# A change to a kernel

A Trainium2 kernel in raw Bass. Each change is traced through the code before it is run; then its result is given, and at the end why.

## The inputs

From the reference program:

~~~python
D_MODEL = 2048
BATCH = 1
SEQ = 256
DEPTH = 1
GRID_W = 64
N_MIXERS = 3
NORM_EPS = 1e-6
NEG_INF = -1e30
DA_HEADS = 8
DA_HEAD_DIM = 128
DA_WIDTH = DA_HEADS * 2 * DA_HEAD_DIM
DA_Q_BLOCK = 128
GLA_HEADS = 4
GLA_KEY_DIM = D_MODEL // 2
GLA_VAL_DIM = D_MODEL
GLA_DK = GLA_KEY_DIM // GLA_HEADS
GLA_DV = GLA_VAL_DIM // GLA_HEADS
GLA_GATE_RANK = 16
GLA_TAU = 16.0
GLA_CHUNK = 64
NA_HEADS = 64
NA_HEAD_DIM = 32
NA_WIDTH = NA_HEADS * NA_HEAD_DIM
NA_ROWS = 8
NA_COLS = 16
MOE_GROUPS = 4
MOE_EXPERTS_PER_GROUP = 8
MOE_EXPERTS = MOE_GROUPS * MOE_EXPERTS_PER_GROUP
MOE_TOP_K = 2
MOE_D_FF = 512
MOE_BLOCK = 128
kernel_name = "hybrid_diffattn_gla_natten_hmoe_encoder"
~~~

The reference program's inputs, by name, type and shape:

~~~text
x: float32 [1, 256, 2048]
c: float32 [1, 2048]
ada_w: float32 [1, 2048, 12288]
ada_b: float32 [1, 12288]
norm1_g: float32 [1, 2048]
norm2_g: float32 [1, 2048]
router_g_w: float32 [1, 2048, 4]
router_g_b: float32 [1, 4]
router_e_w: float32 [1, 2048, 32]
router_e_b: float32 [1, 32]
moe_w_gu: float32 [1, 32, 2048, 1024]
moe_w_d: float32 [1, 32, 512, 2048]
da_w_in: float32 [1, 2048, 6144]
da_w_out: float32 [1, 2048, 2048]
da_lam_q1: float32 [1, 128]
da_lam_k1: float32 [1, 128]
da_lam_q2: float32 [1, 128]
da_lam_k2: float32 [1, 128]
da_subln_g: float32 [1, 256]
gla_w_in: float32 [0, 2048, 6176]
gla_gate_w2_f: float32 [0, 16, 1024]
gla_gate_b_f: float32 [0, 1024]
gla_gate_w2_b: float32 [0, 16, 1024]
gla_gate_b_b: float32 [0, 1024]
gla_norm_g: float32 [0, 512]
gla_w_out: float32 [0, 2048, 2048]
na_w_in: float32 [0, 2048, 6144]
na_rpb: float32 [0, 64, 15, 31]
na_w_out: float32 [0, 2048, 2048]
final_g: float32 [2048]
~~~

## The kernel

This version passes the check below. Parts that the changes do not touch are left out, as marked.

~~~python
import math
from contextlib import ExitStack
import concourse.bass as bass
from concourse import mybir
P = 128
T = 256
TT = T // P
D = 2048
KT = D // P
HEADS, HD = 8, 128
VD = 2 * HD
EXPERTS, GROUPS, PER_GROUP = 32, 4, 8
# ... lines 13 to 22 left out
RING = 6
CH = 4096
OUT_CH = 8
QKV_CH = 3 * HEADS
MOE_CH0 = QKV_CH + OUT_CH
# ... lines 28 to 33 left out
        self.engine, self.sem, self.base, self.n = engine, sem, 0, 0
    def link(self, ins):
        self.n += 1
        ins.then_inc(self.sem, 1)
        self.engine.wait_ge(self.sem, self.base + self.n)
    def start_loop(self, turn, per_turn):
        self.before, self.per_turn = self.base + self.n, per_turn
# ... lines 41 to 44 left out
def encoder_layer(nc, x, c, ada_w, ada_b, norm1_g, norm2_g, router_g_w, router_g_b, router_e_w, router_e_b,
# ... lines 46 to 51 left out
    with ctx:
        def sb(name, shape, dt=f32):
            return ctx.enter_context(nc.sbuf_tensor(name, shape, dt))
        def sem(name):
            return ctx.enter_context(nc.semaphore(name))
        ring = sb("ring", [P, RING, CH])
# ... lines 58 to 60 left out
        arena = sb("arena", [P, 6656])
# ... lines 62 to 64 left out
        before = sb("before", [P, P])
# ... lines 66 to 77 left out
        attn_t = region_a[:].rearrange("p (k t) -> p k t", k=KT)
        y_acc = x_tok
        h_t = region_b[:].rearrange("p (k t) -> p k t", k=KT)
        x_res = region_b[:].rearrange("p (a d) -> p a d", a=TT)
# ... lines 82 to 88 left out
        gate1 = ada_ring[:, 2, :]
# ... lines 90 to 99 left out
        v_tok = carve(2048, 2, TT, VD)
# ... lines 101 to 103 left out
        o_norm = carve(5120, TT, VD)
# ... lines 105 to 112 left out
        a11, a12 = attn_t[:, 0:8, 0:P], attn_t[:, 8:16, 0:P]
        a21, a22 = attn_t[:, 0:8, P:T], attn_t[:, 8:16, P:T]
        s1, s2, s3, s4 = (carve(1024 * i, 8, P) for i in range(4))
        kept_p1, kept_u2, kept_p5, kept_p4 = carve(4096, VD), carve(4352, VD), carve(5120, VD), carve(6144, VD)
# ... lines 117 to 123 left out
        y_tmp = carve(5504, TT, T)
# ... lines 125 to 140 left out
        psum = ctx.enter_context(nc.psum_tensor("psum", [P, 8, 512], f32))
        B_Q, B_K, B_V, B_S, B_AT, B_O, B_MOD = 0, 1, 2, 3, 5, 6, 7
        EARLY = ((0, 0), (0, 1), (1, 2), (0, 2), (1, 0), (1, 1))
        FIRST_WIDE, WIDE = 8, 8
        STEPS = ((0, 2), (2, 4), (4, 8), (8, 12), (12, 16))
        SHIFTED = (1, 2, 4, 6, 8)
        HALF_CH = CH // 2
        EARLY_BANK = (B_Q, B_K, B_S + 1, B_V, B_AT, B_O)
        B_LOGIT = 2
# ... lines 150 to 160 stand in the diff
        QUAD_B, N2_QUAD = 2 * KT, 4 * KT
        SH1, SC1, G1, SH2, SC2, G2 = (KT * i for i in range(6))
        ssq, rstd = stat[:, 0:2], stat[:, 2:4]
        neg_max = stat[:, 4:8].rearrange("p (a b) -> p a b", a=2)
        den = stat[:, 8:12].rearrange("p (a b) -> p a b", a=2)
        rden = stat[:, 12:16].rearrange("p (a b) -> p a b", a=2)
        neg_lam = stat[:, 16:17]
# ... lines 168 to 171 left out
        w_loaded = [sem(f"w_loaded{i}") for i in range(RING)]
        spare_loaded = [sem(f"spare_loaded{i}") for i in range(len(SPARE))]
        half_loaded = sem("half_loaded")
        w_used = sem("w_used")
# ... lines 176 to 195 left out
        a1_ready, h_ready = sem("a1_ready"), sem("h_ready")
        qkv_ready = sem("qkv_ready")
        s_done, s_read, max_ready, e_done, a_ready = map(sem, ("s_done", "s_read", "max_ready", "e_done", "a_ready"))
        at_done, at_copied, o_done, o_squared, o_mean, o_root, o_rstd, o_normed, ot_done, ot_copied = map(
            sem, ("at_done", "at_copied", "o_done", "o_squared", "o_mean", "o_root", "o_rstd", "o_normed",
                  "ot_done", "ot_copied"))
        last_d, last_o, part_squared, part_gained, scaled = map(
# ... lines 203 to 209 stand in the diff
        x1_mean, x1_root = sem("x1_mean"), sem("x1_root")
        x1_transposed, x1_copied, logits_added, router_scaled, bias_parted, bias_spread, y_started = map(
            sem, ("x1_transposed", "x1_copied", "logits_added", "router_scaled", "bias_parted", "bias_spread",
                  "y_started"))
        shifted, route_exp, assigned, ranked, tables_ready = map(
            sem, ("shifted", "route_exp", "assigned", "ranked", "tables_ready"))
        selw_ready, counted = sem("selw_ready"), sem("counted")
# ... lines 217 to 234 left out
        def early_cols(j):
            return slice(D * j, D * j + 2 * VD)
        def pair_cols(j):
            return slice(2 * VD + D * j, 4 * VD + D * j)
# ... lines 239 to 244 left out
        def whole_loads(n):
            return n // RING + 1 - (2 if n % RING < 3 else 1)
        def slot16(s):
            return ring[:, s, :].rearrange("p (k n) -> p k n", k=KT)
        def moe_at(m, j):
            skipped = sum(sp < (m, j) for sp in SPARE) if isinstance(m, int) else len(SPARE)
            return MOE_CH0 + j - skipped
        def moe_slot(m, j):
            return moe_at(m, j) % RING
        def moe_loads(m, j):
            return m + whole_loads(moe_at(m, j))
        def slot_free(m, j):
            if not isinstance(m, int):
                return m * RING + (MOE_CH0 + j - RING + 1)
            last = moe_at(m, j) + RING * (m - 1)
            read = {RING * i + moe_at(i, k): MOE_CH0 + RING * i + k + 1
                    for i in range(m + 1) for k in range(RING) if (i, k) not in SPARE}
# ... lines 262 to 283 left out
        def by_feature(row):
            return row.rearrange("p (q kk) -> p kk q", kk=RUN)
# ... lines 286 to 289 left out
        def tile_columns(n):
            return slice(4 * FIRST_WIDE + 8 * n, 4 * FIRST_WIDE + 8 * n + 8)
        def out_chunk(row, ch):
            return by_tile(row[:, 512 * (ch // 2):512 * (ch // 2 + 1)])[:, :, 64 * (ch % 2):64 * (ch % 2) + 64]
        block = ctx.enter_context(nc.Block())
        @block.sync
        def _(sp):
            sp.dma_start(x_tok, x[0].rearrange("(a p) d -> p a d", p=P)).then_inc(x_loaded, 16)
            def load_head(h, par):
                for j in range(3):
                    sp.wait_ge(w_used, h * 3 + (j - RING + 1))
                    sp.dma_start(slot16(3 * par + j), w_in[:, :, bass.ds(h * VD + D * j, VD)])\
                        .then_inc(w_loaded[3 * par + j], 16)
# ... lines 303 to 341 left out
            sp.wait_ge(w_used, 1)
# ... lines 343 to 346 left out
            sp.wait_ge(w_used, 3)
            load_early(3)
            for j in range(3):
                sp.wait_ge(part_done, 8 + 2 * j)
                sp.dma_start(half_slot(3 + j, 1), w_in[:, 12:16, pair_cols(j)]).then_inc(w_loaded[3 + j], 16)
# ... lines 352 to 365 left out
            for ch in range(OUT_CH):
                n = QKV_CH + ch
                sp.wait_ge(w_used, n - RING + 1)
                sp.dma_start(slot16(n % RING), w_out[:, :, VD * ch:VD * (ch + 1)]).then_inc(w_loaded[n % RING], 16)
# ... lines 370 to 377 left out
            def load_item(m, e, parts=range(RING), first=0):
                gu, dn = w_gu(e), w_d(e)
                for turn, j in enumerate(parts, first):
                    if isinstance(m, int) and (m, j) in SPARE:
                        continue
                    sp.wait_ge(w_used, slot_free(m, turn))
                    s = moe_slot(m, turn)
                    if isinstance(m, int) and (m, j) == HALF_SPARE:
                        sp.dma_start(ring[:, s, D:].rearrange("p (j x) -> p j x", j=1),
                                     gu[:, j:j + 1, D:]).then_inc(w_loaded[s], 16)
                    elif j < 4:
                        sp.dma_start(ring[:, s, :].rearrange("p (j x) -> p j x", j=1),
                                     gu[:, j:j + 1, :]).then_inc(w_loaded[s], 16)
                    else:
# ... lines 392 to 398 stand in the diff
            sp.wait_ge(w_used, MOE_CH0)
            load_spare(sp, 2)
            sp.wait_ge(logits_added, OUT_CH)
            sp.dma_start(half_home.rearrange("p (j x) -> p j x", j=1),
                         w_gu(HALF_SPARE[0])[:, HALF_SPARE[1]:HALF_SPARE[1] + 1, 0:D]).then_inc(half_loaded, 16)
            load_item(1, 1)
            load_item(2, 2)
# ... lines 406 to 423 left out
            for q in range(4):
                sp.wait_ge(w_used, slot_free(m, SECOND_DOWN + q // 2))
# ... lines 426 to 428 left out
            def store(a, lo, hi):
                sp.dma_start(out[0, P * a:P * (a + 1), lo:hi], x_res[:, a, lo:hi]).then_inc(stored, 16)
# ... lines 431 to 440 left out
        def _(gp):
# ... lines 442 to 466 left out
            gp.wait_ge(w_used, MOE_CH0 + RING + 1)
# ... lines 468 to 477 left out
            for q in range(3):
                cols = slice(512 * q, 512 * (q + 1))
                gp.wait_ge(y_added, extra_groups * 8 + (8 * (MAIN - 1) + TT * q + TT))
                nc.gpsimd.tensor_tensor(x_res[:, :, cols], y_acc[:, :, cols],
                                        final_gain[:, cols].unsqueeze(1).to_broadcast([P, TT, 512]), ALU.mult)\
                    .then_inc(part_gained, 1)
        @block.tensor
        def _(pe):
            mm = nc.tensor.matmul
            pe.wait_ge(vecs_loaded, 176)
            pe.wait_ge(consts_ready, 4)
            nc.tensor.transpose(psum[:, B_MOD, 0:54], raw_vecs[0:54, :], ident[0:54, 0:54])\
                .then_inc(vecs_transposed, 1)
            nc.tensor.transpose(psum[:, B_MOD, 128:160], raw_adab[0:32, :], ident[0:32, 0:32])
            for kk in range(RUN):
                last = nc.tensor.transpose(psum[:, B_MOD, 256 + 32 * kk:276 + 32 * kk],
# ... lines 494 to 496 left out
            mm(psum[:, B_O, 0:2], ones[:], lam_tmp[:, 0:2], start=True, stop=True).then_inc(lam_summed, 1)
            def sum_into(par, src):
                for j in range(4):
                    last = mm(psum[:, B_MOD, 4 * par + j:4 * par + j + 1], src[:, P * j:P * (j + 1)], ones[:, 0:1],
# ... lines 501 to 509 left out
            def sum_rows(n):
                pe.wait_ge(ada_used, FIRST_WIDE * ADA_CH + 8 * n + 8)
                pe.wait_ge(mod_ready, FIRST_WIDE + 2 * n)
                for q in range(4):
                    j, kk = q // 2, 2 * (q % 2)
                    last = mm(psum[32 * q:32 * q + 32, B_MOD, 0:2 * P].rearrange("p (kk f) -> p kk f", kk=2), ones[:, 0:32],
# ... lines 516 to 518 left out
            def turn_rows(n):
                pe.wait_ge(rows_kept, n + 1)
                for i in range(2):
                    last = nc.tensor.transpose(psum[:, B_MOD, 2 * P + P * i:2 * P + P * (i + 1)],
# ... lines 523 to 530 left out
            for _ in range(WARM_X):
                mm(psum[:, B_GU, 0:T], ident[:], x_tok[:, 0, 0:T], start=True, stop=True)
            for r in range(8):
# ... lines 534 to 537 left out
                for k in (2 * r, 2 * r + 1):
                    for a in range(TT):
                        at = (k % 2) * T + a * P
                        last = mm(psum[:, r % 4, at:at + P], x_tok[:, a, P * k:P * (k + 1)], rstd_diag[:, a, :],
                                  start=True, stop=True)
                last.then_inc(x_transposed, 1)
            for _ in range(WARM_H):
                mm(psum[:, B_GU, 0:T], ident[:], x_tok[:, 0, 0:T], start=True, stop=True)
            sum_mod(0, 0)
            def scores(h, par):
# ... lines 548 to 555 left out
                for a in range(TT):
                    if h:
                        pe.wait_ge(s_read, h * 2 + (a - 1))
                    for i in range(2):
                        last = mm(psum[:, B_S + a, T * i:T * (i + 1)], q_t[:, par, i, P * a:P * (a + 1)],
                                  k_t[:, par, i, :], start=True, stop=True)
                    last.then_inc(s_done, 1)
            def transpose_probs(h):
# ... lines 564 to 567 left out
                for a in range(TT):
                    pe.wait_ge(a_ready, h * 2 + (a + 1))
                    for kk in range(TT):
                        at = (TT * a + kk) * P
                        last = nc.tensor.transpose(psum[:, B_AT, at:at + P], prob[:, a, 0, P * kk:P * (kk + 1)],
                                                   ident[:])
                last.then_inc(at_done, 1)
            def attend(h, par):
# ... lines 576 to 580 left out
                for a in range(TT):
                    for kk in range(TT):
                        last = mm(psum[:, B_O, VD * a:VD * (a + 1)], prob_t[:, a, kk, :], v_tok[:, par, kk, :],
                                  start=kk == 0, stop=kk == TT - 1)
                last.then_inc(o_done, 1)
            def transpose_out(h):
                for a in range(TT):
                    pe.wait_ge(o_normed, h * 2 + (a + 1))
                    for half in range(2):
                        at = half * T + a * P
                        last = nc.tensor.transpose(psum[:, B_AT, at:at + P], o_norm[:, a, P * half:P * (half + 1)],
# ... lines 592 to 598 left out
            def qk_product(h, par, j, between=None):
                s = 3 * par + j
                pe.wait_ge(w_loaded[s], w_turn(h, par))
                bank_free(h, j)
                for i in range(2):
                    if i and between:
                        between()
                    for k in range(KT):
                        last = mm(psum[:, B_Q + j, T * i:T * (i + 1)], slot16(s)[:, k, P * i:P * (i + 1)],
                                  h_t[:, k, :], start=k == 0, stop=k == KT - 1)
                last.then_inc(w_used, 1)
            def v_product(h, par):
                s = 3 * par + 2
                pe.wait_ge(w_loaded[s], w_turn(h, par))
                bank_free(h, 2)
                for a in range(TT):
                    for k in range(KT):
                        last = mm(psum[:, B_V, VD * a:VD * (a + 1)], h_t[:, k, P * a:P * (a + 1)],
                                  slot16(s)[:, k, :], start=k == 0, stop=k == KT - 1)
                last.then_inc(w_used, 1)
# ... lines 619 to 631 left out
            def product(bank, j, w, kk, k, i, a, **flags):
                h = h_t[:, k, :]
                if j == 2:
                    lhs, rhs = h[:, P * a:P * (a + 1)], w[:, kk, VD * i:VD * (i + 1)]
                else:
                    lhs, rhs = w[:, kk, VD * i + P * a:VD * i + P * (a + 1)], h
                return mm(psum[:, bank, T * a:T * (a + 1)], lhs, rhs, **flags)
# ... lines 639 to 653 left out
            def pair_part(q, u):
# ... lines 655 to 658 left out
                for a in range(2):
                    for kk in range(4):
                        last = product(B_S, j, half_slot(3 + j, q % 2), kk, 4 * q + kk, i, a, start=kk == 0, stop=kk == 3)
                last.then_inc(part_done, 1)
            def rest_product(h, j, between=None):
                if h == 2:
                    pe.wait_ge(w_loaded[3 + j], 16)
# ... lines 666 to 674 left out
                last.then_inc(rest_done if h == 2 else w_used, 1)
# ... lines 676 to 680 left out
            for n in range(6):
                last = early_part(n, 1)
                if n == 5:
                    last.then_inc(w_used, 1)
                pair_part(0, n)
            sum_both(2)
            for n in range(6):
                last = early_part(n, 2)
                if n == 5:
                    last.then_inc(w_used, 2)
                    sum_both(4)
                pair_part(1, n)
            for n in range(6):
                last = early_part(n, 3)
                if n == 5:
                    last.then_inc(w_used, 3)
# ... lines 697 to 702 left out
            early_part(5, 4).then_inc(w_used, 3)
# ... lines 704 to 718 left out
            attend(2, 0)
            scores(3, 1)
            head(4, 0, (lambda: sum_rows(1), lambda: turn_rows(1), lambda: sum_rows(2)), between=lambda: transpose_out(2))
            head(5, 1, (lambda: turn_rows(2), lambda: sum_rows(3), lambda: turn_rows(3)))
            head(6, 0, (lambda: sum_rows(4), lambda: turn_rows(4), lambda: sum_rows(5)))
            head(7, 1, (lambda: turn_rows(5), lambda: sum_rows(6), lambda: turn_rows(6)))
            last_head = HEADS - 1
# ... lines 726 to 737 stand in the diff
                    for k in range(k0, k1):
                        last = mm(psum[:, OUT_BANK[ch], VD * a:VD * (a + 1)], attn_t[:, k, P * a:P * (a + 1)],
                                  slot16(n % RING)[:, k, :], start=k == 0 and a == 0, stop=k == KT - 1,
                                  skip_group_check=True)
                if k1 == KT:
                    last.then_inc(w_used, 1)
            def out_loaded(ch):
                n = QKV_CH + ch
                pe.wait_ge(w_loaded[n % RING], 16 * whole_loads(n))
            done_k = 2 * (HEADS - 1)
            pe.wait_ge(ot_copied, done_k - 2)
            out_loaded(0)
# ... lines 750 to 753 left out
            out_loaded(1)
# ... lines 755 to 762 left out
            def transpose_x1(ch):
                pe.wait_ge(x1_ready, ch // 2 * 2 + 2)
                if ch >= 2:
                    pe.wait_ge(x1_copied, ch - 1)
                for k in range(2):
                    for a in range(TT):
                        at = k * T + a * P
                        last = nc.tensor.transpose(psum[:, ch % 2, at:at + P], x_res[:, a, P * (2 * ch + k):P * (2 * ch + k + 1)],
                                                   ident[:])
                last.then_inc(x1_transposed, 1)
            def transpose_last(a):
                pe.wait_ge(x1_ready, PAIR + 2 * a + 2)
                pe.wait_ge(x1_copied, PAIR - 1 + a)
                for k in range(4):
                    cols = slice(P * (2 * PAIR + k), P * (2 * PAIR + k + 1))
                    last = nc.tensor.transpose(psum[:, a, P * k:P * (k + 1)], x_res[:, a, cols], ident[:])
                last.then_inc(x1_transposed, 1)
            def add_logits_last(a):
                pe.wait_ge(x1_copied, PAIR + a + 1)
                rows = x1_t[:, a, :, :].rearrange("p k t -> p (k t)")
                for k in range(4):
                    last = mm(psum[:, B_LOGIT, 36 * a:36 * (a + 1)], rows[:, P * k:P * (k + 1)],
                              router_wa[:, 2 * PAIR + k, :], start=False, stop=k == 3, skip_group_check=True)
                last.then_inc(logits_added, 1)
            def add_logits(ch):
                pe.wait_ge(x1_copied, ch + 1)
                if ch == 0:
                    pe.wait_ge(router_scaled, 1)
                for a in range(TT):
                    for k in range(2):
                        last = mm(psum[:, B_LOGIT, 36 * a:36 * (a + 1)], x1_t[:, ch % 2, k, P * a:P * (a + 1)],
                                  router_wa[:, 2 * ch + k, :], start=ch == 0 and a == 0 and k == 0, stop=False,
                                  skip_group_check=True)
                last.then_inc(logits_added, 1)
            pe.wait_ge(diag_ready, 1)
            pe.wait_ge(qkv_ready, QKV_CH - 6)
            turn_rows(WIDE - 1)
            for i, b in enumerate(GATE1_BANK):
                if b == B_MOD:
                    pe.wait_ge(mod_ready, 24)
                spread_diag(i, b)
            def block_product(bank, lhs, ch, k0, more=False):
                w = slot16((QKV_CH + ch) % RING)
                for k in range(8):
                    last = mm(psum[:, bank, 0:VD], lhs[:, k, :], w[:, k0 + k, :], start=k == 0 and not more,
                              stop=k == 7, skip_group_check=True)
                return last
            def two_chunks(p):
                c1, c2, bank = FIRST_BLOCKS + 2 * p, FIRST_BLOCKS + 2 * p + 1, BLOCK_BANKS[p]
                out_loaded(c1)
                if p:
                    pe.wait_ge(block_read, 1)
                block_product(bank["u"], a11, c1, 0).then_inc(block_done, 1)
                out_loaded(c2)
                pe.wait_ge(blocks_ready, 1)
                if p:
                    pe.wait_ge(block_kept, 3)
                block_product(bank["s4b22"], s4, c2, 8).then_inc(block_done, 1)
                if p == 0:
                    pe.wait_ge(gate_ready, 4)
                    pe.wait_ge(bias_parted, 1)
                    mm(psum[:, B_MOD, 0:36], ones[:], bias_part, start=True, stop=True).then_inc(bias_spread, 1)
                else:
                    add_logits(0)
                    add_logits(1)
                    pe.wait_ge(block_read, 2)
                block_product(bank["a12b21"], a12, c1, 8).then_inc(block_done, 1)
# ... lines 830 to 832 left out
                pe.wait_ge(t_ready, 4 * p + 3)
                pe.wait_ge(block_kept, 4 * p + 1)
                block_product(bank["u"], s2, c2, 8, more=True).then_inc(block_done, 1)
                if p:
                    pe.wait_ge(block_read, 4)
                block_product(bank["s1t1"], s1, c1, 0).then_inc(block_done, 1)
                if p == 0:
                    transpose_x1(0)
                    transpose_x1(1)
                pe.wait_ge(block_kept, 4 * p + 2)
                block_product(bank["u"], s3, c2, 0, more=True).then_inc(block_done, 1)
                if p:
                    add_logits(2)
                    add_logits(3)
# ... lines 847 to 875 stand in the diff
            mm(psum[:, B_HT, 0:32], before[:], chosen[:, 0, :], start=True, stop=True)
            mm(psum[:, B_HT, 32:64], before[:], chosen[:, 1, :], start=True, stop=False)
            mm(psum[:, B_HT, 32:64], ones[:], chosen[:, 0, :], start=False, stop=True).then_inc(ranked, 1)
            mm(psum[:, B_D + 1, 0:32], ones[:], chosen[:, 0, :], start=True, stop=False)
            mm(psum[:, B_D + 1, 0:32], ones[:], chosen[:, 1, :], start=False, stop=True).then_inc(counted, 1)
            def moe_group(g, first=False, tail=False):
                pe.wait_ge(sel_ready, g + 1)
                if not first:
                    pe.wait_ge(y_added, g * 8)
                def gather(q):
                    for kk in range(4):
                        for a in range(TT):
                            k = 4 * q + kk
                            last = mm(psum[:, B_G + q, P * kk:P * (kk + 1)], x_res[:, a, P * k:P * (k + 1)],
                                      sel[:, a, :, :].rearrange("p a b -> p (a b)"), start=a == 0, stop=a == TT - 1)
                    last.then_inc(gathered, 1)
                def last_two():
                    m = g * QUAD + 2
                    for i, turn in ((2, 0), (3, SECOND_GU)):
                        for j in range(4):
                            s = moe_slot(m, turn + j)
                            pe.wait_ge(w_loaded[s], moe_loads(m, turn + j) * 16)
                            if j == 0:
                                pe.wait_ge(hid_ready, g * QUAD + i)
                            for kk in range(4):
                                k = 4 * j + kk
                                w = hidden_tiles(ring[:, s, 2 * FF * kk:2 * FF * (kk + 1)])
                                for n in range(4):
                                    last = mm(psum[32 * n:32 * n + 32, B_GU, 0:256].rearrange("p (a b) -> p a b", a=2),
                                              x_items[:, k, SLOTS * i:SLOTS * (i + 1)], w[:, :, n // 2, n % 2, :],
                                              start=k == 0, stop=k == KT - 1)
                            last.then_inc(w_used, 1)
# ... lines 908 to 911 left out
                    for j in range(2):
                        s = moe_slot(m, FIRST_DOWN + j)
                        w = ring[:, s, :].rearrange("p (k n f) -> p k n f", k=2, n=4)
                        pe.wait_ge(w_loaded[s], moe_loads(m, FIRST_DOWN + j) * 16)
                        for kk in range(2):
                            k = 2 * j + kk
                            for n in range(4):
                                last = mm(psum[32 * n:32 * n + 32, B_D, :], hid_t[:, k, :], w[:, kk, n, :],
                                          start=k == 0, stop=k == FT - 1)
                        last.then_inc(w_used, 1)
                    pe.wait_ge(ht_copied, g * QUAD + 4)
                    def products(q):
# ... lines 924 to 930 left out
                        for k in range(FT):
                            for n in range(4):
                                last = mm(psum[32 * n:32 * n + 32, B_D + (q + 1) % 2, 0:P], hid_t2[:, k, :],
                                          last_block(q)[:, k, P * n:P * (n + 1)], start=k == 0, stop=k == FT - 1)
                        last.then_inc(last_d, 1)
                    def add(q):
                        pe.wait_ge(last_o, 4 * (q + 1))
                        for a in range(TT):
# ... lines 939 to 941 left out
                            mm(psum[:, B_G + p % 4, :], sel_t[:, a, :], o_items[:, 512 * q:512 * (q + 1)],
# ... lines 943 to 952 left out
                for i in range(2 if tail else QUAD):
                    m = g * QUAD + i
                    for j in range(4):
# ... lines 956 to 962 left out
                        else:
                            pe.wait_ge(w_loaded[s], moe_loads(m, j) * 16)
# ... lines 965 to 970 left out
                        for kk in range(4):
# ... lines 972 to 974 left out
                            for n in range(4):
                                last = mm(psum[32 * n:32 * n + 32, B_GU, 0:256].rearrange("p (a b) -> p a b", a=2),
# ... lines 977 to 979 left out
                        if j < 3:
                            last.then_inc(w_used, 1)
                    last.then_inc(w_used, 1)
# ... lines 983 to 997 left out
                    for j in (4, 5):
                        s = moe_slot(m, j)
                        w = ring[:, s, :].rearrange("p (k n f) -> p k n f", k=2, n=4)
                        pe.wait_ge(w_loaded[s], moe_loads(m, j) * 16)
                        for kk in range(2):
                            k = 2 * (j - 4) + kk
                            for n in range(4):
                                last = mm(psum[32 * n:32 * n + 32, B_D + i % 2, :], hid_t[:, k, :], w[:, kk, n, :],
                                          start=k == 0, stop=k == FT - 1)
                        last.then_inc(w_used, 1)
# ... lines 1008 to 1018 left out
                for a in range(TT):
                    for n in range(4):
# ... lines 1021 to 1026 left out
                        mm(psum[:, B_G + n, :], sel_t[:, a, :], o_items[:, 512 * n:512 * (n + 1)],
# ... lines 1028 to 1041 left out
        def _(act):
# ... lines 1043 to 1053 left out
            A(lam_tmp[:, 2:4], psum[:, B_O, 0:2], ACT.Exp).then_inc(lam_exp, 1)
# ... lines 1055 to 1072 left out
            def copy_qkv(h, par, j):
                dst = (q_t, k_t, v_tok)[j][:, par, :, :].rearrange("p a b -> p (a b)")
                n = EARLY.index((h, j)) if h < 2 else None
                if n is None:
                    act.wait_ge(w_used, h * 3 + (j + 1))
                elif n < 5:
                    act.wait_ge(early_done, n + 1)
                else:
                    act.wait_ge(w_used, 9)
                A(dst, psum[:, B_Q + j if n is None else EARLY_BANK[n], :], ACT.Copy,
                  scale=HD ** -0.5 if j == 0 else 1.0).then_inc(qkv_ready, 1)
            def copy_probs(h):
                act.wait_ge(at_done, h + 1)
                A(prob_t.rearrange("p a b c -> p (a b c)"), psum[:, B_AT, :], ACT.Copy).then_inc(at_copied, 1)
            def norm_out(h):
                act.wait_ge(o_done, h + 1)
                for a in range(TT):
                    A(o_norm[:, a, :], psum[:, B_O, VD * a:VD * (a + 1)], ACT.Square,
# ... lines 1091 to 1094 left out
                for a in range(TT):
                    A(o_norm[:, a, :], psum[:, B_O, VD * a:VD * (a + 1)], ACT.Copy,
                      scale=omid[:, a:a + 1]).then_inc(o_normed, 1)
            def copy_out(h):
                act.wait_ge(ot_done, h + 1)
                for half in range(2):
                    A(attn_t[:, bass.ds(h * 2 + half, 1), :].rearrange("p a b -> p (a b)"),
                      psum[:, B_AT, T * half:T * (half + 1)], ACT.Copy,
# ... lines 1103 to 1125 left out
            def keep_part(q, u):
# ... lines 1127 to 1130 left out
                A((part_more if q else part_sum)(i, j), psum[:, B_S, :], ACT.Copy, scale=HD ** -0.5 if j == 0 else 1.0)\
# ... lines 1132 to 1142 left out
            def keep_rows(n):
                act.wait_ge(mod_summed, FIRST_WIDE + n + 1)
                A(rows_of(n), psum[:, B_MOD, 0:2 * P], ACT.Copy).then_inc(rows_kept, 1)
# ... lines 1146 to 1166 left out
            def keep_gate1(n, b):
                act.wait_ge(gate_spread, n + 1)
                A(by_feature(gate1[:, 512 * n:512 * (n + 1)]), by_tile(psum[:, b, :]), ACT.Copy).then_inc(gate_ready, 1)
# ... lines 1170 to 1174 left out
            act.wait_ge(w_used, QKV_CH)
            for j in range(4):
                for a in range(TT):
                    cols = slice(512 * j, 512 * (j + 1))
                    A(by_tile(x_res[:, a, cols]), by_feature(x_nat[:, a, cols]), ACT.Copy).then_inc(x_turned, 1)
            for n, b in enumerate(GATE1_BANK):
                keep_gate1(n, b)
            def square(i, ch, a):
                if i:
                    act.wait_ge(x1_squared, i)
                A(junk.rearrange("p (kk q) -> p kk q", kk=RUN), out_chunk(x_res[:, a, :], ch), ACT.Square,
# ... lines 1186 to 1192 left out
            def keep_chunks(c):
                for ch in (c, c + 1):
                    act.wait_ge(x1_ready, ch + 1)
# ... lines 1196 to 1199 left out
            def keep_block(dst, bank, scale=1.0):
                A(dst, psum[:, bank, 0:VD], ACT.Copy, scale=scale).then_inc(block_kept, 1)
            for p in range(2):
                c2, bank = FIRST_BLOCKS + 2 * p + 1, BLOCK_BANKS[p]
                act.wait_ge(block_done, 6 * p + 1)
                keep_block(kept_p1, bank["u"])
                if p:
                    keep_chunks(2)
                act.wait_ge(block_done, 6 * p + 4)
                keep_block(kept_u2, bank["u"])
                act.wait_ge(block_done, 6 * p + 5)
                keep_block(kept_p5, bank["s1t1"])
                if p == 0:
# ... lines 1213 to 1223 stand in the diff
            act.wait_ge(shifted, 1)
            A(rt_exp_in, rt_exp_in, ACT.Exp).then_inc(route_exp, 1)
            act.wait_ge(shifted, 2)
            A(rt_gap, rt_gap, ACT.Exp).then_inc(route_exp, 1)
            def keep_spread(vec, first_spread, by_quads):
                for n in range(4):
                    act.wait_ge(gate_spread, first_spread + n)
                    dst, src = vec[:, 512 * n:512 * (n + 1)], psum[:, B_G + n, :]
                    if by_quads:
                        dst, src = by_feature(dst), by_tile(src)
                    A(dst, src, ACT.Copy).then_inc(gate_ready, 1)
            def moe_group(g, first=False, tail=False):
                for i in range(QUAD):
                    m = g * QUAD + i
                    if tail and i == 3:
                        act.wait_ge(w_used, (g * QUAD + 2) * RING + (MOE_CH0 + SECOND_GU + 4))
                    else:
                        act.wait_ge(w_used, m * RING + (MOE_CH0 + 4))
# ... lines 1242 to 1248 left out
                    if first and i == 1:
                        act.wait_ge(w_used, MOE_CH0 + RING + 2)
# ... lines 1251 to 1280 left out
            A(x_res[:, 0, SCALED:1536], x_res[:, 0, SCALED:1536], ACT.Copy, scale=rstd[:, 0:1]).then_inc(scaled, 1)
            A(x_res[:, 1, 0:1536], x_res[:, 1, 0:1536], ACT.Copy, scale=rstd[:, 1:2]).then_inc(scaled, 1)
        @block.vector
        def _(dve):
# ... lines 1285 to 1289 left out
            v.tensor_copy(vcols[:], psum[:, B_MOD, 0:54]).then_inc(cols_ready, 1)
            step.link(v.tensor_copy(adab[:], psum[:, B_MOD, 128:160]))
            v.tensor_copy(quads[:].rearrange("p (j kk) -> p kk j", kk=RUN),
                          psum[:, B_MOD, 256:384].rearrange("p (kk j) -> p kk j", kk=RUN)[:, :, 0:20]).then_inc(cols_ready, 1)
# ... lines 1294 to 1306 left out
            step.link(v.tensor_tensor(neg_lam, lam_tmp[:, 3:4], lam_tmp[:, 2:3], ALU.subtract))
# ... lines 1308 to 1343 left out
            def keep_mod(n):
# ... lines 1345 to 1347 left out
                v.tensor_tensor(by_row(mod[:, tile_columns(n)]),
                                psum[:, B_MOD, 2 * P:].rearrange("p (i q r) -> p i q r", i=2, q=4)[:, :, :, 0],
                                by_row(quads[:, 8 * n:8 * n + 8]), ALU.add).then_inc(mod_ready, 2)
            def keep_first(b):
                def by_vec(t, at):
                    return t[:, 0:2 * KT].rearrange("p (s k) -> p s k", s=2)[:, :, at]
                src = psum[:, B_MOD, 4 * (b % 2):4 * (b % 2) + 4]
                dve.wait_ge(mod_summed, b + 1)
                if b < 2:
                    at = slice(2 * b, 2 * b + 2)
                    v.tensor_tensor(by_vec(mod, at), src.rearrange("p (s k) -> p s k", s=2), by_vec(adab, at), ALU.add)\
                        .then_inc(mod_ready, 1)
                else:
                    at = slice(4 * (b // 2), 4 * (b // 2) + 4)
# ... lines 1362 to 1370 left out
            def add_parts():
                for n in range(3):
                    at = slice(1024 * n, 1024 * (n + 1))
# ... lines 1374 to 1395 left out
            def add_bias(h):
                step.link(v.tensor_scalar(neg_dist, neg_dist, 0.5, None, ALU.mult))
                for a in range(TT):
# ... lines 1399 to 1401 left out
                    v.tensor_tensor(prob[:, a, :, :], psum[:, B_S + a, :].rearrange("p (i k) -> p i k", i=2),
# ... lines 1403 to 1413 left out
            def out_rstd(h):
                dve.wait_ge(o_squared, h * 2 + 2)
                v.tensor_scalar(omid, osq, 1.0 / VD, EPS, ALU.mult, ALU.add).then_inc(o_mean, 1)
# ... lines 1417 to 1421 left out
            def keep_rest(h, j):
                if h == 2:
                    dve.wait_ge(rest_done, j + 1)
                else:
                    dve.wait_ge(w_used, 10 + j)
# ... lines 1427 to 1482 left out
            step.link(v.tensor_tensor(s1, a21, a22, ALU.add))
            step.link(v.tensor_tensor(s2, s1, a11, ALU.subtract))
            step.link(v.tensor_tensor(s3, a11, a21, ALU.subtract))
            v.tensor_tensor(s4, a12, s2, ALU.subtract).then_inc(blocks_ready, 1)
# ... lines 1487 to 1498 left out
            def add_chunk(ch):
                cols = slice(VD * ch, VD * (ch + 1))
                dve.wait_ge(w_used, QKV_CH + ch + 1)
                if ch:
                    dve.wait_ge(x1_ready, ch)
                v.tensor_tensor(y_tmp, psum[:, OUT_BANK[ch], :].rearrange("p (a n) -> p a n", a=TT),
                                gate1[:, cols].unsqueeze(1).to_broadcast([P, TT, VD]), ALU.mult).then_inc(y_read, 1)
                dve.wait_ge(y_read, ch + 1)
                for a in range(TT):
                    x1 = out_chunk(x_res[:, a, :], ch)
                    ins = v.tensor_tensor(x1, x1, by_feature(y_tmp[:, a, :]), ALU.add)
                ins.then_inc(x1_ready, 1)
            y = y_tmp[:, 0, :]
            def add_block(a, ch):
                step.link(v.tensor_tensor(y, y, gate1[:, VD * ch:VD * (ch + 1)], ALU.mult))
                x1 = out_chunk(x_res[:, a, :], ch)
                return v.tensor_tensor(x1, x1, by_feature(y), ALU.add)
            def two_chunks(p):
                c1, c2, bank = FIRST_BLOCKS + 2 * p, FIRST_BLOCKS + 2 * p + 1, BLOCK_BANKS[p]
                w1, w2 = slot16((QKV_CH + c1) % RING), slot16((QKV_CH + c2) % RING)
                b11, b21, b12, b22 = w1[:, 0:8, :], w1[:, 8:16, :], w2[:, 0:8, :], w2[:, 8:16, :]
                def made(count):
                    dve.wait_ge(t_ready, 4 * p + count)
                for n in (QKV_CH + c1, QKV_CH + c2):
                    dve.wait_ge(w_loaded[n % RING], 16 * whole_loads(n))
                dve.wait_ge(block_done, 6 * p + 1)
                v.tensor_tensor(b11, b12, b11, ALU.subtract).then_inc(t_ready, 1)
                made(1)
                v.tensor_tensor(b12, b22, b12, ALU.subtract).then_inc(t_ready, 1)
                made(2)
                dve.wait_ge(block_done, 6 * p + 2)
                v.tensor_tensor(b22, b22, b11, ALU.subtract).then_inc(t_ready, 1)
                made(3)
                if p == 0:
# ... lines 1533 to 1537 left out
                    step.link(v.tensor_tensor(router_b[:], router_b[:], psum[:, B_MOD, 0:36], ALU.add))
                dve.wait_ge(block_done, 6 * p + 3)
                v.tensor_tensor(b21, b22, b21, ALU.subtract).then_inc(t_ready, 1)
                made(4)
                def read(count):
                    dve.wait_ge(block_read, 4 * p + count)
                dve.wait_ge(x1_ready, c1)
                dve.wait_ge(block_kept, 4 * p + 1)
                v.tensor_tensor(y, psum[:, bank["a12b21"], 0:VD], kept_p1, ALU.add).then_inc(block_read, 1)
                read(1)
                step.link(add_block(0, c1))
                dve.wait_ge(block_kept, 4 * p + 3)
                v.tensor_tensor(y, psum[:, bank["s4b22"], 0:VD], kept_p5, ALU.add).then_inc(block_read, 1)
                read(2)
                step.link(v.tensor_tensor(y, y, kept_u2, ALU.add))
                step.link(add_block(0, c2))
                dve.wait_ge(block_done, 6 * p + 6)
                v.tensor_tensor(y, psum[:, bank["u"], 0:VD], kept_p5, ALU.add).then_inc(block_read, 1)
                read(3)
                step.link(add_block(1, c2))
                dve.wait_ge(block_kept, 4 * p + 4)
# ... lines 1559 to 1578 stand in the diff
            dve.wait_ge(x1_root, 1)
            step.link(v.reciprocal(rstd, rstd))
            dve.wait_ge(logits_added, OUT_CH)
            for a in range(TT):
                step.link(v.scalar_tensor_tensor(out=logits[:, a, :], in0=psum[:, B_LOGIT, 36 * a:36 * (a + 1)],
                                                 scalar=rstd[:, a:a + 1], in1=router_b[:], op0=ALU.mult,
                                                 op1=ALU.add))
# ... lines 1586 to 1594 left out
            v.tensor_tensor(rt_exp_in, lg, r_top.unsqueeze(2).to_broadcast([P, TT, GROUPS]), ALU.subtract)\
# ... lines 1596 to 1605 left out
            v.tensor_tensor(rt_gap, r_e2, r_e1, ALU.subtract).then_inc(shifted, 1)
# ... lines 1607 to 1630 left out
            def plan_further_items():
# ... lines 1632 to 1641 left out
                step.link(v.tensor_tensor(first, upto, n_over, ALU.subtract))
# ... lines 1643 to 1654 left out
                step.link(v.tensor_tensor(item_a, slot_no[:, 0:EXTRA], item_a, ALU.subtract))
# ... lines 1656 to 1668 left out
            def moe_group(g, tab, first_group=False, tail=False):
# ... lines 1670 to 1676 left out
                for q in range(4):
                    ks = slice(4 * q, 4 * q + 4)
# ... lines 1679 to 1689 left out
                def keep_last(q):
                    dve.wait_ge(last_d, q + 1)
                    for n in range(4):
                        rows, cols = slice(32 * n, 32 * n + 32), slice(512 * q + P * n, 512 * q + P * (n + 1))
                        v.tensor_tensor(o_items[96:P, cols], psum[rows, B_D + (q + 1) % 2, 0:P], gate2[rows, cols],
                                        ALU.mult).then_inc(last_o, 1)
                def add_last(q):
                    for a in range(TT):
                        p = TT * q + a
                        cols = slice(512 * q, 512 * (q + 1))
                        dve.wait_ge(y_done, g * 8 + (p + 1))
                        v.tensor_tensor(y_acc[:, a, cols], y_acc[:, a, cols], psum[:, B_G + p % 4, :], ALU.add)\
                            .then_inc(y_added, 1)
                for i in range(QUAD):
# ... lines 1704 to 1711 left out
                    if tail and i == 3:
                        i = 2
                        dve.wait_ge(w_used, (g * QUAD + 2) * RING + (MOE_CH0 + FIRST_DOWN + 2))
                    else:
                        dve.wait_ge(w_used, m * RING + (MOE_CH0 + 6))
                    for n in range(4):
                        cols = slice(512 * n, 512 * (n + 1))
                        o, src = o_items[32 * i:32 * i + 32, cols], psum[32 * n:32 * n + 32, B_D + i % 2, :]
                        if first_group:
                            v.tensor_copy(o, src).then_inc(o_ready, 1)
                        else:
                            v.tensor_tensor(o, src, gate2[32 * n:32 * n + 32, cols], ALU.mult).then_inc(o_ready, 1)
# ... lines 1724 to 1735 left out
                if first_group:
                    dve.wait_ge(gate_ready, 12)
                    dve.wait_ge(o_ready, 4 * QUAD)
                    for n in range(4):
                        cols = slice(512 * n, 512 * (n + 1))
# ... lines 1741 to 1743 left out
                for a in range(TT):
                    for n in range(4):
                        at = 4 * a + n
                        cols = slice(512 * n, 512 * (n + 1))
# ... lines 1748 to 1777 left out
            v.tensor_scalar(x_res[:, 0, 0:SCALED], x_res[:, 0, 0:SCALED], rstd[:, 0:1], None, ALU.mult).then_inc(out_ready, 1)
# ... lines 1779 to 1799 left out
~~~

## The check

Each version is built for the chip and then run in the instruction-level simulator with its race detector on. The run must end, and the outputs must be finite and agree with the reference within bounds. A version can fail by a data race, a semaphore race, a deadlock, NaN or inf, wrong values, a read of memory that it has not written, or a refusal by the build. The simulator fills memory that was never written with NaN and refuses most reads of bytes that still belong to an earlier tile.

## Change 1, to the kernel above

~~~diff
--- before.py
+++ after.py
@@ -150,11 +150,11 @@
         KEEP_WARM, WARM_X, WARM_H = 10, 6, 4
         OUT_BANK = (B_Q, B_K)
         PAIR = OUT_CH - 2
-        PAIR_ORDER = ((0, PAIR), (0, PAIR + 1), (1, PAIR), (1, PAIR + 1))
-        PAIR_BANK = (B_O, B_AT, B_S + 1, B_S)
+        LAST_ORDER = ((0, PAIR), (0, PAIR + 1), (1, PAIR + 1), (1, PAIR))
         FIRST_BLOCKS = 2
         BLOCK_BANKS = (dict(u=B_AT, s4b22=B_O, a12b21=B_S, s1t1=B_S + 1, a22t4=B_MOD),
-                       dict(u=B_S, s4b22=B_S + 1, a12b21=B_O, s1t1=B_AT, a22t4=B_MOD))
+                       dict(u=B_S, s4b22=B_S + 1, a12b21=B_O, s1t1=B_AT, a22t4=B_MOD),
+                       dict(u=B_AT, s4b22=B_S + 1, a12b21=B_O, s1t1=B_S))
         GATE1_BANK = (B_V, B_S, B_S + 1, B_MOD)
         B_G, B_GU, B_HT, B_D = 0, 4, 5, 6
         C_G, N1_G, F_G, SUB_G, LAM = 0, 16, 32, 48, 50
@@ -203,7 +203,6 @@
             sem, ("last_d", "last_o", "part_squared", "part_gained", "scaled"))
         last_loaded = [sem(f"last_loaded{i}") for i in range(4)]
         diag_ready, gate_spread, gate_ready = sem("diag_ready"), sem("gate_spread"), sem("gate_ready")
-        pair_done = sem("pair_done")
         blocks_ready, t_ready, block_done, block_kept, block_read = map(
             sem, ("blocks_ready", "t_ready", "block_done", "block_kept", "block_read"))
         y_read, x1_ready, x1_squared = sem("y_read"), sem("x1_ready"), sem("x1_squared")
@@ -392,7 +391,7 @@
                         sp.dma_start(ring[:, s, :].rearrange("p (j x) -> p j x", j=1),
                                      dn[:, j - 4:j - 3, :]).then_inc(w_loaded[s], 16)
             load_item(0, 0, parts=range(5))
-            sp.wait_ge(w_used, QKV_CH + PAIR)
+            sp.wait_ge(block_done, 18)
             load_spare(sp, 0, halves=(0,))
             load_spare(sp, 1, halves=(0,))
             load_item(0, 0, parts=(5,), first=5)
@@ -726,12 +725,6 @@
             def spread_diag(n, b):
                 mm(psum[:, b, :], ones[:], diag[:, 4 * n:4 * n + 4, :].rearrange("p a b -> p (a b)"),
                    start=True, stop=True).then_inc(gate_spread, 1)
-            def out_half(ch, a, bank):
-                n = QKV_CH + ch
-                for k in range(KT):
-                    last = mm(psum[:, bank, 0:VD], attn_t[:, k, P * a:P * (a + 1)], slot16(n % RING)[:, k, :],
-                              start=k == 0, stop=k == KT - 1)
-                return last
             def out_part(ch, k0, k1):
                 n = QKV_CH + ch
                 for a in range(TT):
@@ -847,29 +840,39 @@
                     pe.wait_ge(block_kept, 4)
                 pe.wait_ge(t_ready, 4 * p + 4)
                 block_product(bank["a22t4"], a22, c1, 8).then_inc(w_used, 2)
+            def last_two_chunks():
+                c1, c2, bank = PAIR, PAIR + 1, BLOCK_BANKS[2]
+                out_loaded(c1)
+                pe.wait_ge(block_kept, 7)
+                block_product(bank["u"], a11, c1, 0).then_inc(block_done, 1)
+                transpose_x1(4)
+                transpose_x1(5)
+                out_loaded(c2)
+                pe.wait_ge(block_read, 6)
+                block_product(bank["s4b22"], s4, c2, 8).then_inc(block_done, 1)
+                add_logits(4)
+                add_logits(5)
+                pe.wait_ge(block_read, 5)
+                block_product(bank["a12b21"], a12, c1, 8).then_inc(block_done, 1)
+                pe.wait_ge(t_ready, 9)
+                pe.wait_ge(block_read, 8)
+                block_product(bank["s1t1"], s1, c1, 0).then_inc(block_done, 1)
+                pe.wait_ge(t_ready, 11)
+                pe.wait_ge(block_kept, 9)
+                block_product(bank["u"], s2, c2, 8, more=True).then_inc(block_done, 1)
+                pe.wait_ge(block_kept, 10)
+                block_product(bank["u"], s3, c2, 0, more=True).then_inc(block_done, 1)
+                transpose_last(0)
+                pe.wait_ge(t_ready, 12)
+                pe.wait_ge(block_kept, 11)
+                block_product(bank["u"], a22, c1, 8, more=True).then_inc(w_used, 2)
             two_chunks(0)
             two_chunks(1)
-            for i, (a, ch) in enumerate(PAIR_ORDER):
-                if a == 0:
-                    out_loaded(ch)
-                if i == 1:
-                    pe.wait_ge(block_kept, 7)
-                else:
-                    pe.wait_ge(block_read, (5, None, 6, 8)[i])
-                last = out_half(ch, a, PAIR_BANK[i])
-                last.then_inc(w_used if a else pair_done, 1)
-                if i == 0:
-                    transpose_x1(4)
-                    transpose_x1(5)
-                if i == 1:
-                    add_logits(4)
-                    add_logits(5)
-                if i == 2:
-                    transpose_last(0)
+            last_two_chunks()
             add_logits_last(0)
             transpose_last(1)
             add_logits_last(1)
-            pe.wait_ge(y_read, 5)
+            pe.wait_ge(block_read, 12)
             for _ in range(KEEP_WARM):
                 mm(psum[:, B_GU, 0:T], ident[:], x_res[:, 0, 0:T], start=True, stop=True)
             pe.wait_ge(assigned, 1)
@@ -1213,11 +1216,19 @@
                     keep_chunks(0)
                 act.wait_ge(w_used, QKV_CH + c2 + 1)
                 keep_block(kept_p4, bank["a22t4"], scale=-1.0)
+            bank = BLOCK_BANKS[2]
+            act.wait_ge(block_done, 13)
+            keep_block(kept_p1, bank["u"])
             keep_chunks(4)
-            for i, (a, ch) in enumerate(PAIR_ORDER):
+            act.wait_ge(block_done, 17)
+            keep_block(kept_u2, bank["u"])
+            for i, (a, ch) in enumerate(LAST_ORDER):
+                if i == 1:
+                    act.wait_ge(block_done, 18)
+                    keep_block(kept_p4, bank["u"])
                 act.wait_ge(x1_ready, PAIR + i + 1)
                 square(TT * PAIR + i, ch, a)
-                if ch == OUT_CH - 1:
+                if i % 2:
                     keep_x1(PAIR + a)
             act.wait_ge(x1_mean, 1)
             A(rstd, rstd, ACT.Sqrt).then_inc(x1_root, 1)
@@ -1559,20 +1570,49 @@
                 v.tensor_tensor(y, psum[:, bank["u"], 0:VD], kept_p4, ALU.add).then_inc(block_read, 1)
                 read(4)
                 add_block(1, c1).then_inc(x1_ready, 2)
+            def last_two_chunks():
+                c1, c2, bank = PAIR, PAIR + 1, BLOCK_BANKS[2]
+                w1, w2 = slot16((QKV_CH + c1) % RING), slot16((QKV_CH + c2) % RING)
+                b11, b21, b12, b22 = w1[:, 0:8, :], w1[:, 8:16, :], w2[:, 0:8, :], w2[:, 8:16, :]
+                for n in (QKV_CH + c1, QKV_CH + c2):
+                    dve.wait_ge(w_loaded[n % RING], 16 * whole_loads(n))
+                dve.wait_ge(block_done, 13)
+                v.tensor_tensor(b11, b12, b11, ALU.subtract).then_inc(t_ready, 1)
+                dve.wait_ge(t_ready, 9)
+                v.tensor_tensor(b12, b22, b12, ALU.subtract).then_inc(t_ready, 1)
+                dve.wait_ge(t_ready, 10)
+                dve.wait_ge(block_done, 14)
+                v.tensor_tensor(b22, b22, b11, ALU.subtract).then_inc(t_ready, 1)
+                dve.wait_ge(t_ready, 11)
+                dve.wait_ge(block_done, 15)
+                v.tensor_tensor(b21, b21, b22, ALU.subtract).then_inc(t_ready, 1)
+                dve.wait_ge(x1_ready, PAIR)
+                dve.wait_ge(block_kept, 9)
+                v.tensor_tensor(y, psum[:, bank["a12b21"], 0:VD], kept_p1, ALU.add).then_inc(block_read, 1)
+                dve.wait_ge(block_read, 9)
+                add_block(0, c1).then_inc(x1_ready, 1)
+                dve.wait_ge(block_done, 16)
+                dve.wait_ge(block_kept, 10)
+                dve.wait_ge(x1_ready, PAIR + 1)
+                v.tensor_tensor(y, psum[:, bank["s4b22"], 0:VD], kept_u2, ALU.add).then_inc(block_read, 1)
+                dve.wait_ge(block_read, 10)
+                step.link(v.tensor_tensor(y, psum[:, bank["s1t1"], 0:VD], y, ALU.add))
+                add_block(0, c2).then_inc(x1_ready, 1)
+                dve.wait_ge(block_kept, 11)
+                dve.wait_ge(x1_ready, PAIR + 2)
+                v.tensor_tensor(y, psum[:, bank["s1t1"], 0:VD], kept_p4, ALU.add).then_inc(block_read, 1)
+                dve.wait_ge(block_read, 11)
+                add_block(1, c2).then_inc(x1_ready, 1)
+                dve.wait_ge(w_used, MOE_CH0)
+                dve.wait_ge(x1_ready, PAIR + 3)
+                v.tensor_tensor(y, psum[:, bank["u"], 0:VD], gate1[:, VD * c1:VD * (c1 + 1)], ALU.mult).then_inc(block_read, 1)
+                dve.wait_ge(block_read, 12)
+                x1 = out_chunk(x_res[:, 1, :], c1)
+                v.tensor_tensor(x1, x1, by_feature(y), ALU.add).then_inc(x1_ready, 1)
             two_chunks(0)
             two_chunks(1)
             step.link(v.tensor_scalar(back8, slot_no[:, 0:8], -1.0, 9.0, ALU.mult, ALU.add))
-            for i, (a, ch) in enumerate(PAIR_ORDER):
-                cols = slice(VD * ch, VD * (ch + 1))
-                if a == 0:
-                    dve.wait_ge(pair_done, i + 1)
-                else:
-                    dve.wait_ge(w_used, QKV_CH + ch + 1)
-                dve.wait_ge(x1_ready, PAIR + i)
-                v.tensor_tensor(y_tmp[:, a, :], psum[:, PAIR_BANK[i], 0:VD], gate1[:, cols], ALU.mult).then_inc(y_read, 1)
-                dve.wait_ge(y_read, i + 3)
-                x1 = out_chunk(x_res[:, a, :], ch)
-                v.tensor_tensor(x1, x1, by_feature(y_tmp[:, a, :]), ALU.add).then_inc(x1_ready, 1)
+            last_two_chunks()
             dve.wait_ge(x1_squared, OUT_CH * TT)
             step.link(v.reduce_sum(ssq, ssq8, X))
             v.tensor_scalar(rstd, ssq, 1.0 / D, EPS, ALU.mult, ALU.add).then_inc(x1_mean, 1)
~~~

### Trace

1. Hunks in order.
 - Constants: PAIR_ORDER and PAIR_BANK go; LAST_ORDER is (0,6),(0,7),(1,7),(1,6). A third BLOCK_BANKS entry has u=5, s4b22=4, a12b21=6, s1t1=3.
 - `pair_done` is removed.
 - sync: the wait before the spare half loads moves from w_used 30 to block_done 18.
 - tensor: `out_half` goes and `last_two_chunks` comes, with seven block products for weight slots 0 and 1. The wait before KEEP_WARM becomes block_read 12.
 - scalar: three keeps (kept_p1, kept_u2, kept_p4), and squares in LAST_ORDER.
 - vector: four in-place weight combinations and four output tiles through `y`.

2. Algebra. Vector leaves t1=b12-b11 in b11, t3=b22-b12 in b12, t2=b22-t1 in b22, and b21-t2=-t4 in b21. Bank u accumulates P1, then s2·t2 (U2), then s3·t3 (U3), then a22·(-t4).
 - C11 = P2 + kept_p1.
 - C12 = P3 + kept_u2 + P5.
 - C22 = P5 + kept_p4, where kept_p4 now holds U3 with scale 1.
 - C21 = bank u times gate1.
 All four match the Winograd form, so the sign change in b21 is consistent with dropping `scale=-1.0`.

3. Counts. Each `two_chunks` gives block_done 6, block_kept 4, block_read 4 and t_ready 4, so the bases are 12, 8, 8, 8. New block_done: P1 13, P3 14, P2 15, P5 16, U2 17, U3 18. New block_kept is 9, 10, 11; block_read 9..12; t_ready 9..12. x1_ready is 6 after both calls, then 7, 8, 9, 10 for (0,6), (0,7), (1,7), (1,6), which matches LAST_ORDER. `transpose_last(0)` waits 8 and `transpose_last(1)` waits 10; both are right. w_used goes 30 to 32 in one step, with no wait in the printed lines that needs 31 before the last product.

4. PSUM banks. Is each bank free at its new first write?
 - Bank 5 (was s1t1 at p=1) was read by scalar's kept_p5: `pe.wait_ge(block_kept, 7)` closes it.
 - Bank 4 (was s4b22) was read at block_read 6, which is waited.
 - Bank 6 (was a12b21) was read at block_read 5, which is waited.
 - Bank 3 (was u) had its last read at block_read 8, which is waited.
 - Adding to u after scalar reads it: U2 waits block_kept 9, U3 waits 10, the last product waits 11.
 - KEEP_WARM writes bank 4 after block_read 12. Vector reads bank 4 in the block_read 10 instruction, so that closes.
 The first u product has start=True and the later ones start=False over the same columns, so the written bits of bank 5 carry the sum. No other matmul enters bank 5 in between; `transpose_x1(4)` and `(5)` go to banks 0 and 1.

5. Weight slots. b11 is rewritten after block_done 13 (P1 finished), b22 after 14 (P3 finished), b21 after 15 (P2 finished). b12 is rewritten before its first read, which follows t_ready 11. Slots are released by w_used 32, after t_ready 12. These close.

6. Deadlock. Tensor's P1 needs block_kept 7, from scalar's p=1 pass. Scalar then keeps kept_p1 and runs `keep_chunks(4)`, which needs x1_ready 5 and 6 and transposes 5 and 6, issued right after P1. Vector's t_ready 9..11 needs block_done 13 and 14. kept_u2 needs block_done 17, which needs t_ready 11 and block_kept 9. kept_p4 needs 18. `transpose_last(0)` needs x1_ready 8, given after block_done 16 and block_kept 10; scalar reaches its second turn with x1_ready 7. Vector's last tile needs w_used 32, which needs block_kept 11 and t_ready 12. No cycle. Sync's block_done 18 depends on loads of chunks 6 and 7 that were issued earlier on its queue.

7. Spare homes are left out. The new wait follows the last product that reads s3, and s1, s2, s4 are read earlier, so the arena's first 4096 columns are released for tensor reads.

8. SBUF keeps: can scalar overwrite a kept buffer while vector still needs the old value? The kept_p1 bytes are arena columns 4096..4351.
 - Old value: written in p=1 (block_kept 5), read by vector in `v.tensor_tensor(y, psum[:, bank["a12b21"], 0:VD], kept_p1, ALU.add)`, which gives block_read 5.
 - New write: `act.wait_ge(block_done, 13)` then `keep_block(kept_p1, bank["u"])`.
 Does block_done 13 imply block_read 5? Before that product, tensor's p=1 waits include block_read 1, block_kept 3, x1_copied 1 and 2, block_read 2, t_ready 7, block_kept 5, block_read 4, block_kept 6, x1_copied 3 and 4, block_kept 4, t_ready 8; then the chunk load and block_kept 7. The largest block_read is 4. t_ready 8 comes from `v.tensor_tensor(b21, b22, b21, ...)`, issued before the vector read of kept_p1, so it proves nothing about that read. `pe.wait_ge(block_read, 6)` and `(block_read, 5)` come only after P1.

9. Can scalar's own waits supply the order? In p=1 it waits block_done 7, x1_ready 3 and 4 in `keep_chunks(2)`, block_done 10, block_done 11 and w_used 30. w_used 30 again rests on t_ready 8. The wait that would prove it, x1_ready 5 or 6, is in `keep_chunks(4)`, placed after the new keep. Lines 830-832 and 1196-1199 are left out. The printed calls need transposes 2 and 3 somewhere, and those wait x1_ready 4, given at the end of p=0. The Trainium skill's overview says the engines run in parallel and synchronize only through semaphores, so issue on vector gives scalar nothing.

10. Comparison with the first handover. At p=1, P1 is preceded by `pe.wait_ge(block_read, 1)`, which covers both the bank and the p=0 read of kept_p1. In the third turn the bank comes from s1t1, so the wait became block_kept 7 and the protection of kept_p1 went with it.

11. The other keeps. kept_u2 is rewritten after block_done 17, which follows t_ready 11, issued after vector's p=1 work. Its p=1 read was linked through `step`, so it is complete. kept_p4 is rewritten after block_done 18, which follows block_read 8. Both close.

12. `y` is rewritten only after x1_ready 6, 7, 8 and 9 in turn, and the s1t1 addition waits block_read 10. These close. The arithmetic and banks hold, and no hang appears. The one open pair is scalar's third write of kept_p1 against vector's p=1 read of it. Timing would usually put the read first, since four tensor products lie between, but no semaphore chain does. A detector that works by order reports it as a data race.

Verdict before the run: it fails with a data race (chance of passing: 17 in 100).

### Result

The version failed with a data race.

~~~text
RaceCondition: Single-core race (core 0)
WRITE(arena) without proper synchronization with prior op READ(arena) which is DVE instruction #462, but this WRITE is only synchronized with DVE instructions through #461.
Prior Instruction I-6208 : DVE TensorTensor wait:S[block_kept]>=5 out=[dt.float32@arena_set+5504:[[6656, 128], [1, 256]]] in=[dt.float32@psum_set+3072:[[4096, 128], [1, 256]], dt.float32@arena_set+4096:[[6656, 128], [1, 256]]] op=AluOpType.add  update:S[block_read]++1
Current Instruction I-4847 : ACT Activation wait:S[block_done]>=13 out=[dt.float32@arena_set+4096:[[6656, 128], [1, 256]]] in=[dt.float32@psum_set+2560:[[4096, 128], [1, 256]], 0, 1, 0] func=ActivationFunctionType.Copy  update:S[block_kept]++1
~~~

## Trying a fix

Step 8 found this pair. The WRITE at arena offset 4096 is scalar's third `keep_block(kept_p1, bank["u"])` after `block_done` 13; the READ is vector's #462, which waits `block_kept` 5 and gives `block_read` 5. The repair must put that fifth count before the write.

~~~diff
--- before.py
+++ after.py
@@ -1219,4 +1219,5 @@
             bank = BLOCK_BANKS[2]
             act.wait_ge(block_done, 13)
+            act.wait_ge(block_read, 5)
             keep_block(kept_p1, bank["u"])
             keep_chunks(4)
~~~

Vector gives `block_read` 5 when its read of the old kept_p1 completes, so the new wait orders the write behind it. That read needs `block_done` 9, `block_kept` 5 and `x1_ready` 4, all given without scalar's third pass, so no cycle arises. Later `block_read` increments follow vector's own wait for 5. The other two keeps are covered by `block_done` 17 and 18. The left-out parts of the spare loads and of `keep_x1` remain the main risk. Chance of passing: 88 in 100.

The patched version passed the check.

The pass confirms that the added wait closes the pair and names no second fault; the patched version was not run on a chip. The patch cures the fault: `block_read` 5 is the increment of the very read that must come first. It gives up only an overlap that was unsafe, and no part of the change. The printed lines show no other keep to mend. The forecast's list of needs omits `t_ready` 8, which scalar's third pass does not supply either.

## Why change 1 failed

A scratch buffer that one engine reads may be rewritten by another engine only after a semaphore chain that includes the last read. The rule comes from the detector's message and from the Trainium skill's overview, by which engines run in parallel and meet only through semaphores.

Before the change `kept_p1` was written twice, and `pe.wait_ge(block_read, 1)` ahead of the p=1 product covered the one rewrite. A chip has no ordering here either. A late vector read would take the new P1 for the old one; how often is not run.

The trace in hindsight. The trace found the real cause. Steps 8 and 9 decided it, and step 10 named the earlier protection correctly.

Step 12's "four tensor products lie between" holds in tensor's program order, counted from the product behind block_done 9 to the new P1.

Step 9 touches left-out lines, and the message bears out its conclusion. The patched version adds one wait and passes, which agrees with steps 4, 5, 6 and 11 as far as the simulator checks them.

To carry over. When a new turn reuses a scratch buffer but takes its PSUM bank from a different earlier role, check the buffer's last reader separately: the wait that frees the bank may no longer cover the buffer that the same wait protected in the turn before.
